# A change to a kernel

A Trainium2 kernel in raw Bass. Each change is traced through the code before it is run; then its result is given, and at the end why.

## The inputs

From the reference program:

~~~python
D_MODEL = 1024
BATCH = 1
SEQ = 128
DEPTH = 1
DEC_BATCH = 1
DEC_SEQ = 1024
PAST_LEN = 128
GRID_W = 64
H_A = 8
DK_A = 128
DV_A = 128
D_QK = H_A * DK_A
D_VA = H_A * DV_A
CHUNK = 64
CONV_K = 4
CONV_PAD_L = 2
D_B = 1024
NB_B = 8
BW_B = D_B // NB_B
LRU_C = 8.0
EPS = 1e-6
OFF_QKV = 2 * D_QK + D_VA
OFF_ZA = OFF_QKV + D_VA
OFF_XB = OFF_ZA + D_B
OFF_ZB = OFF_XB + D_B
IN_COLS = OFF_ZB + 4 * H_A
kernel_name = 'hybrid_gdn_rglru_prefix_diffusion_step'
~~~

The reference program's inputs, by name, type and shape:

~~~text
x_prompt: float32 [1, 128, 1024]
x_sample: float32 [1, 1024, 1024]
state_a_fwd: float32 [1, 1, 8, 128, 128]
state_a_bwd: float32 [1, 1, 8, 128, 128]
state_b_fwd: float32 [1, 1, 1024]
state_b_bwd: float32 [1, 1, 1024]
c: float32 [1, 1024]
c_ctx: float32 [1024]
norm_w: float32 [1, 1024]
w_mod: float32 [1, 1024, 3072]
b_mod: float32 [1, 3072]
w_in: float32 [1, 1024, 6176]
conv_a_w: float32 [1, 4, 3072]
conv_a_b: float32 [1, 3072]
a_log_fwd: float32 [1, 8]
dt_bias_fwd: float32 [1, 8]
a_log_bwd: float32 [1, 8]
dt_bias_bwd: float32 [1, 8]
onorm_a_w: float32 [1, 128]
conv_b_w: float32 [1, 4, 1024]
conv_b_b: float32 [1, 1024]
lru_wa_fwd: float32 [1, 8, 128, 128]
lru_ba_fwd: float32 [1, 1024]
lru_wx_fwd: float32 [1, 8, 128, 128]
lru_bx_fwd: float32 [1, 1024]
lru_lambda_fwd: float32 [1, 1024]
lru_wa_bwd: float32 [1, 8, 128, 128]
lru_ba_bwd: float32 [1, 1024]
lru_wx_bwd: float32 [1, 8, 128, 128]
lru_bx_bwd: float32 [1, 1024]
lru_lambda_bwd: float32 [1, 1024]
w_proj_a: float32 [1, 1024, 1024]
w_proj_b: float32 [1, 1024, 1024]
w_gate: float32 [1, 1024, 2048]
b_gate: float32 [1, 2048]
w_out: float32 [1, 1024, 1024]
final_norm_w: float32 [1024]
~~~

## The kernel

This version passes the check below. Parts that the changes do not touch are left out, as marked.

~~~python
from contextlib import ExitStack
import concourse.bass as bass
import numpy as np
from concourse import mybir
F32 = mybir.dt.float32
F32R = mybir.dt.float32r
ALU = mybir.AluOpType
ACT = mybir.ActivationFunctionType
AX = mybir.AxisListType
P = 128
D = 1024
KT = D // P
H = 8
CTX, LAT = 128, 1024
TOK = CTX + LAT
NT = TOK // P
TG = 3
NG = NT // TG
GW = TG * P
# ... lines 20 to 26 left out
RAW = PAD_L + CTX + GAP + LAT + 1
CONV = RAW - GAP
LAT0 = CTX + GAP
# ... lines 30 to 32 left out
PA_NORM = 120
# ... lines 34 to 46 left out
    out = [r <= c, r >= c, r < c, r > c, r == c, np.ones((P, P))]
    return np.concatenate([np.asarray(m, np.float32) for m in out], axis=1)
M_TRIU, M_TRIL, M_STRIU, M_STRIL, M_ID, M_ONE = 0, 1, 2, 3, 4, 5
NM = M_ONE + 1
class Resident:
    def __init__(self, nc, ctx):
# ... lines 53 to 62 stand in the diff
        self.rate = sb("lru_rate", [P, 2, DIRS, H])
        self.newb = sb("new_state_b_cols", [P, DIRS, H])
    def column(self, kind, h, d, t):
        return self.gates[:, kind, d, h, t:t + 1]
class Shared:
    def __init__(self, nc, ctx):
        sb = lambda name, shape, dt=F32: ctx.enter_context(nc.sbuf_tensor(name, shape, dt))
        self.wst = sb("w", [P, 2, KT, P])
        with (nc.sbuf_tensor("w_mod_third", [P, 3, D], F32) as self.third,
              nc.sbuf_tensor("b_mod_third", [P, D // 4], F32) as self.third_b,
              nc.sbuf_tensor("mod_third", [P, D // 4], F32) as self.third_row):
# ... lines 74 to 80 left out
        with nc.sbuf_tensor("o_w_hi4", [P, D], F32R) as self.hi4, nc.sbuf_tensor("o_w_lo4", [P, D], F32R) as self.lo4:
# ... lines 82 to 113 left out
def front_stage(nc, R, A, oa, rows, decay_rows, gate_rows, W):
    with ExitStack() as ctx:
# ... lines 116 to 120 left out
        B = 32
        Q = P // B
        BB = B * B
        wst, whi, wlo, dt = W.wst[:, 0], W.whi, W.wlo, W.dt
        R.gates = sb("gates", [P, 5, DIRS, H, NT])
# ... lines 126 to 136 left out
        with nc.sbuf_tensor("wg_hl", [P, KT, 8 * H], F32R) as wghl:
            pass
        wghi, wglo = wghl[:, :, 0:4 * H], wghl[:, :, 4 * H:8 * H]
        qg = sb("d_qg", [P, DIRS, NT, P])
        flat_of = lambda v: v[:, :, :].rearrange("p t c -> p (t c)")
        hf = flat_of(umat).rearrange("p (a c) -> p a c", a=2)
# ... lines 143 to 145 left out
        wg = kqf[:, 640 + TOK:896 + TOK].rearrange("p (k n) -> p k n", k=KT)
# ... lines 147 to 167 left out
        gain = sb("gain", [P, 2, KT])
        shift = sb("shift", [P, 2, KT])
# ... lines 170 to 180 left out
        root = sb("d_root", [P, NT])
# ... lines 182 to 195 left out
        spans = lambda g: ((PAD_L, 0, CTX), (PAD_L + LAT0, CTX, GW)) if g == 0 else ((PAD_L + GAP + g * GW, 0, GW),)
# ... lines 197 to 202 left out
        rc = (slice(0, 3 * B), slice(B, P))
        S = {n: sem("d_" + n) for n in (
            "w_in", "w_hi", "w_lo",  "proj_mm", "proj_out", "clear", "taps", "tap0", "silu", "sq_q", "ssq_mm", "ssq",
            "kt", "ssk", "kn", "ssk4", "nc", "root", "kk", "u", "bf", "bb", "bin", "uz", "x_set", "t1", "t2",
            "w1d", "w1p", "w2c", "w2p", "w_lod", "tz", "vt_mm", "vt", "kq_mm", "kqt", "mt", "mt_out", "it", "it_out", "eg_in0", "eg_in1",
# ... lines 208 to 214 stand in the diff
        w_in = A["w_in"][0].rearrange("(k p) n -> p k n", p=P)
        conv_a = A["conv_a_w"][0].rearrange("a (r p) -> (a r) p", p=P)
        row1 = lambda name: A[name][0].rearrange("(r p) -> r p", p=P)
        bcast = lambda name: A[name].broadcast_to([P, H])
        sources = [
# ... lines 220 to 240 left out
        S.update(xc_hi=S["x_rstd"], xc_lo=S["x_n"], gw_hi=S["x_t"], gw_lo=S["x_e"])
# ... lines 242 to 263 left out
            return (3 - level) * B if d == 0 else level * B
        def back_at(level, d, p):
            return (back_row(level, d) + p * (2 if level == 3 else 1 if d else 3) * B) % P
        def back_parts(level):
            return ((0, NT),) if level == 1 else ((0, 5), (5, NT))
        def mod_rows(i):
# ... lines 270 to 277 stand in the diff
            return slice(n * B, n * B + 2)
        def mt_bank(n):
            return bank[(0, 1, 3)[n % NG]]
        def front_sync(sp):
            def load(j):
                if j:
# ... lines 284 to 298 left out
            def x_load(t):
# ... lines 300 to 302 left out
                sp.dma_start(R.xin[:, t, :], src).then_inc(S[f"x{t % NX}"], 16)
            def mod_load(n):
                half_, k = divmod(n, KT)
                if n >= NW:
                    sp.wait_ge(S[f"wm{n % NW}"], 16 * (n // NW))
                if n >= NOWN:
                    sp.wait_ge(S["mod_k"], KT)
                src = A["w_mod"][0, k * P:(k + 1) * P, 0:2 * D].rearrange("p (a c) -> p a c", a=2)
                sp.dma_start(wmod[n].rearrange("p (a c) -> p a c", a=2), src[:, :, half_ * 512:(half_ + 1) * 512]
# ... lines 312 to 350 left out
            def third_in(k):
                if k == 3:
                    sp.wait_ge(S["taps"], 3 * H)
# ... lines 354 to 422 left out
        def front_gpsimd(pool):
# ... lines 424 to 438 left out
            def low(j):
                pool.wait_ge(S["w_hi"], j + 1)
                pool.tensor_tensor(wlo[:, j % 2], wst[:, :, :], whi[:, j % 2].bitcast(F32),
                                   ALU.subtract).then_inc(S["w_lo"], 1)
# ... lines 443 to 460 left out
            pool.wait_ge(S["mod_k"], 4)
# ... lines 462 to 464 left out
            pool.wait_ge(S["mod_k"], KT)
# ... lines 466 to 470 left out
            for h in range(H):
# ... lines 472 to 474 left out
                pool.tensor_tensor(root[:, :], ssk4[:, :], half[:, 1, :], ALU.pow).then_inc(S["root"], 1)
                pool.wait_ge(S["root"], 2 * h + 1)
                pool.tensor_scalar(root[:, :], root[:, :], -1.0, None, ALU.mult).then_inc(S["root"], 1)
# ... lines 478 to 521 left out
        def front_scalar(act):
            def high(j):
                act.wait_ge(S["w_in"], 16 * j + 16)
                if j >= 2:
                    act.wait_ge(S["proj_mm"], (j - 1) * NG)
                act.activation(whi[:, j % 2], wst[:, :, :], ACT.Copy).then_inc(S["w_hi"], 1)
# ... lines 528 to 537 left out
            def next_key(h, g):
                if g == 0:
                    act.wait_ge(S["taps"], order(h, 1) + 1)
# ... lines 541 to 544 left out
            def next_value(h, g):
                if g == 0:
                    act.wait_ge(S["taps"], 3 * h + 3)
# ... lines 548 to 557 left out
            def z_out(h, g):
                if g == 0:
                    if h < H - 1:
                        act.wait_ge(S["taps"], 3 * h + 4)
# ... lines 562 to 564 left out
            def first_tap(h, s):
# ... lines 566 to 575 left out
                act.activation(dst, src[:, 0:CONV], ACT.Identity, scale=par(0), bias=par(4)).then_inc(S["tap0"], 1)
            def silu(h, s):
                act.wait_ge(S["taps"], order(h, s) + 1)
                dst = (k2[:, h % 2, :], v2[:, :], q2[:, :])[s]
                act.activation(dst, dst, ACT.Silu).then_inc(S["silu"], 1)
            def silu_value(h, part):
# ... lines 582 to 584 left out
                else:
                    act.wait_ge(S["taps"], order(h, 1) + 1)
# ... lines 587 to 592 left out
            def decays(h, n):
                d, t = divmod(n, NT)
                act.wait_ge(S["dsel"], h * DIRS + d + 1)
                act.activation(dt[:, n, :], dt[:, n, :], ACT.Exp, scale=-1.0, bias=R.column(G_NEGCUM, h, d, t)
# ... lines 597 to 605 left out
            def branch_scale(h):
                act.wait_ge(S["ro"], h + 1)
                for t in range(NT):
                    src = kacc[:, 0, :] if t == 0 else bank[(t - 1) // 4][:, (t - 1) % 4 * P:((t - 1) % 4 + 1) * P]
                    act.activation(kacc[:, t, :], src, ACT.Copy, scale=ro[:, t:t + 1]).then_inc(S["kacc"], 1)
            def z_silu(h):
                act.wait_ge(S["proj_out"], (block_of(h, 3) + 1) * NG)
                z = row_of(h, 3)[:, PAD_L:PAD_L + CONV]
                act.activation(z, z, ACT.Silu).then_inc(S["z2"], 1)
            act.dma_start(R.ident[:, :], A["consts"][:, M_ID * P:(M_ID + 1) * P + 1]).then_inc(S["ident_in"], 16)
            act.wait_ge(S["c_done"], 1)
            act.activation(sct[:, :], craw[:, :, :].rearrange("p a k -> p (a k)"), ACT.Tanh, scale=0.5
                           ).then_inc(S["sil_c_t"], 1)
            def normalise(t):
                act.wait_ge(S["x_rstd"], t + 1)
                if t >= 2:
                    act.wait_ge(S["x_t"], t - 1)
                act.activation(xn[t % 2], R.xin[:, t, :], ACT.Copy, scale=rstd[:, t:t + 1]).then_inc(S["x_n"], 1)
            for t in range(NT):
# ... lines 625 to 627 left out
                act.activation(xsq, R.xin[:, t, :], ACT.Square, accum_out=ss[:, t:t + 1]).then_inc(S["x_sq"], 1)
                if t:
                    normalise(t - 1)
            normalise(NT - 1)
            high(0)
            act.wait_ge(S["wg_in"], 16)
            act.activation(wghi, wg, ACT.Copy).then_inc(S["wg_hi"], 1)
# ... lines 635 to 650 stand in the diff
            latent_rows(1)
            act.wait_ge(S["h_fa"], 1)
# ... lines 653 to 664 stand in the diff
                act.activation(gfeat[:, g * GW:(g + 1) * GW], bank[5 + g][0:8 * H, 0:GW], ACT.Copy).then_inc(S["g_row"], 1)
            act.wait_ge(S["clear"], 5)
            for g in range(NG):
                act.wait_ge(S["proj_mm"], g + 1)
                for at, lo, hi in spans(g):
                    ins = act.activation(row_of(-1, 0)[:, at:at + hi - lo], bank[2 + g][:, lo:hi], ACT.Copy)
                ins.then_inc(S["proj_out"], 1)
            high(2)
            evac(1, 0, row_of(-1, 2))
            act.wait_ge(S["gates_raw"], 1)
            act.activation(gu, gt, ACT.Exp, scale=-1.0).then_inc(S["act_exp"], 1)
            act.activation(ea[:, :, :], alog[:, :, :], ACT.Exp).then_inc(S["act_exp"], 1)
            act.wait_ge(S["gates_raw"], 2)
            act.activation(lu[:, :], lr[:, :], ACT.Exp, scale=-1.0).then_inc(S["act_exp"], 1)
            act.wait_ge(S["dve_w"], 2)
            act.activation(gl, gw, ACT.Ln).then_inc(S["act_ln"], 1)
            act.activation(ll[:, :], lw[:, :], ACT.Ln).then_inc(S["act_ln"], 1)
            for d in range(DIRS):
                act.activation(R.gates[:, G_BETA, d].rearrange("p h t -> p t h"),
                               graw[:, :, (2 * d + 1) * H:(2 * d + 2) * H], ACT.Tanh, scale=0.5).then_inc(S["act_th"], 1)
# ... lines 685 to 688 left out
            act.activation(flat(G_NEGCUM), bank[2][:, 0:NI * H], ACT.Copy, scale=-1.0).then_inc(S["cum_exp"], 1)
# ... lines 690 to 694 left out
            high(3)
# ... lines 696 to 702 left out
            for h in range(H):
# ... lines 704 to 730 left out
                for b in range(Q):
                    bs = slice(b * B, (b + 1) * B)
                    act.activation(temp[bs, :].rearrange("p (b n) -> p n b", n=B)[:, NT:NI, :], umat[bs, NT:NI, bs],
                                   ACT.Copy).then_inc(S["bb"], 1)
                if h:
                    branch_scale(h - 1)
                def values(g):
                    act.wait_ge(S["vt_mm"], h * NG + g + 1)
                    act.wait_ge(S["root"], 2 * h + 2)
                    for t in range(TG * g, TG * (g + 1)):
                        mm = act.activation(vt[:, t, :], bank[(4, 5, 2)[g]][:, t % TG * P:(t % TG + 1) * P], ACT.Copy,
                                            scale=root[:, t:t + 1])
# ... lines 743 to 762 left out
                if last:
                    act.wait_ge(S["gl_mm"], KT)
                    act.activation(W.third_row[:, :], bank[3][:, 0:D // 4], ACT.Copy).then_inc(S["gl_row"], 1)
# ... lines 766 to 786 left out
                def back_out(level):
                    width = level * B
                    for p, (t0, t1) in reversed(tuple(enumerate(back_parts(level)))):
                        for d in range(DIRS if level < 3 else 1):
# ... lines 791 to 794 left out
                            act.activation((w1, w2)[d][row0:row0 + B, d * NT + t0:d * NT + t1, col:col + width],
                                           back_bank(level, d, p)[at:at + B, 0:(t1 - t0) * width].rearrange(
                                               "p (t c) -> p t c", c=width), ACT.Copy).then_inc(S["it_out"], 1)
# ... lines 798 to 801 left out
                for s in range(STEPS):
# ... lines 803 to 812 left out
                    if s == 0:
                        for d in range(DIRS):
# ... lines 815 to 817 left out
                            act.activation(state0[:, d, :], bank[2 + 2 * d][:, P:2 * P], ACT.Copy).then_inc(S["st0"], 1)
                        act.wait_ge(S["ov"], (h * STEPS + 1) * DIRS)
                        act.activation(kacc[:, 0, :], bank[0][:, 0:P], ACT.Copy).then_inc(S["o0"], 1)
# ... lines 821 to 836 left out
                    elif last and s == 2:
                        act.wait_ge(S["xtaps"], 1)
                        act.activation(W.xch, W.xc, ACT.Copy).then_inc(S["xc_hi"], 1)
                    elif last and s == 3:
                        act.wait_ge(W.sems["gw_in"], 64)
                        act.activation(W.gwh[:, :, :], W.gw[:, :, :], ACT.Copy).then_inc(S["gw_hi"], 1)
# ... lines 843 to 849 left out
        def front_tensor(pe):
            ident = R.ident[:, 0:P]
            ones = R.ident[:, P:P + 1]
            def project(j, g, ks=range(KT)):
# ... lines 854 to 859 left out
                ts = slice(g * GW, (g + 1) * GW)
                for k in ks:
                    mm = split_product(pe, proj_bank(gi)[:, 0:GW], whi[:, j % 2, k, :], wlo[:, j % 2, k, :],
                                       R.hhi[:, k, ts], R.hlo[:, k, ts], k, k == KT - 1)
# ... lines 864 to 874 left out
            pe.transpose(bank[4][:, 0:2 * KT], crow, R.ident[0:2 * KT, 0:2 * KT]).then_inc(S["c_t"], 1)
            for half_ in range(2):
                for j in range(2):
                    keep_busy(pe, bank[half_][:, j * P:(j + 1) * P], ident, 4)
# ... lines 879 to 881 left out
            def modulate(n):
                half_, k = divmod(n, KT)
                pe.wait_ge(S[f"wm{n % NW}"], 16 * (n // NW + 1))
                for i in range(Q):
                    mm = pe.matmul(bank[half_][mod_rows(i), 0:256], sc[:, :, k], wmod[n][:, i * 256:(i + 1) * 256],
                                   start=(k == 0), stop=(k == KT - 1))
                mm.then_inc(S["mod_k"], 1)
            def turn_x(n):
                if n >= 2:
                    pe.wait_ge(S["x_e"], n - 1)
# ... lines 892 to 894 left out
                                      xn[n % 2][:, k * P:(k + 1) * P], ident)
                mm.then_inc(S["x_t"], 1)
            def turn_columns(half_):
                pe.wait_ge(S["mod_row"], half_ + 1)
                for j in range(2):
                    mm = pe.transpose(mod_bank(half_)[:, j * P:(j + 1) * P], modrow[:, half_, j * P:(j + 1) * P], ident)
# ... lines 901 to 907 stand in the diff
                for g in range(NG):
# ... lines 909 to 916 stand in the diff
                        mm.then_inc(S["proj_mm"], 1)
                for g in range(NG):
                    ts = slice(g * GW, (g + 1) * GW)
                    mm = pe.matmul(bank[5 + g][0:8 * H, 0:GW], wghl[:, k, :], R.hlo[:, k, ts], start=False,
                                   stop=(k == KT - 1))
                return mm
# ... lines 923 to 946 left out
            pe.wait_ge(S["x_e"], NT - 1)
# ... lines 948 to 950 left out
            mm.then_inc(S["rows_t"], 1)
# ... lines 952 to 955 left out
            turn_columns(0)
            idle(5)
            low_done(pe, 0)
            pe.wait_ge(S["wg_lo"], 1)
# ... lines 960 to 966 left out
            modulate(11)
            modulate(12)
            modulate(13)
            first_high(2)
            first_low(2)
# ... lines 972 to 978 stand in the diff
                mm = first_low(k)
            mm.then_inc(S["g_mm"], 1)
            project(1, 0)
            pe.wait_ge(S["g_row"], NG)
            for t in range(NT):
                mm = pe.transpose(gate_parts(t), gfeat[:, t * P:(t + 1) * P], R.ident[0:8 * H, 0:8 * H])
            mm.then_inc(S["g_t"], 1)
# ... lines 986 to 997 left out
            pe.wait_ge(S["g_copy"], 1)
# ... lines 999 to 1207 left out
        def front_vector(dve):
            n_own = [0]
            def link(ins):
                n_own[0] += 1
                ins.then_inc(S["own"], 1)
                dve.wait_ge(S["own"], n_own[0])
            def conv(h, s, taps):
# ... lines 1215 to 1217 left out
                for a in taps:
# ... lines 1219 to 1223 left out
                    else:
                        ins = dve.scalar_tensor_tensor(out=dst, in0=src[:, a:a + CONV], scalar=par(a),
# ... lines 1226 to 1228 left out
                    else:
                        ins.then_inc(S["taps"], 1)
            def value_tap(h, a, part):
# ... lines 1232 to 1237 left out
                ins = dve.scalar_tensor_tensor(out=v2[:, c0:c1], in0=row_of(h - 1, 1)[:, a + c0:a + c1], scalar=par,
                                               in1=v2[:, c0:c1], op0=ALU.mult, op1=ALU.add)
                ins.then_inc(S["taps" if a == TAPS - 1 and part == NTHIRD - 1 else "vtap"], 1)
            def lru_tap(a):
# ... lines 1242 to 1246 left out
                else:
                    dve.wait_ge(S["tap_x"], a)
                    ins = dve.scalar_tensor_tensor(out=W.xc, in0=rows[:, 0, a:a + CONV], scalar=par(a), in1=W.xc,
# ... lines 1250 to 1256 left out
            def branch_out(h, g):
                dve.wait_ge(S["z2"], h + 1)
                dve.wait_ge(S["ot"], h * NG + g + 1)
                for at, lo, hi in spans(g):
                    dve.scalar_tensor_tensor(out=cc[:, g * GW + lo:g * GW + hi], in0=bank[(3, 0, 1)[g]][:, lo:hi],
                                             scalar=R.par[:, PB_ONORM:PB_ONORM + 1], in1=row_of(h, 3)[:, at:at + hi - lo],
                                             op0=ALU.mult, op1=ALU.mult).then_inc(S["fin"], 1)
            def low(j):
                dve.wait_ge(S["w_hi"], j + 1)
                dve.tensor_tensor(wlo[:, j % 2], wst[:, :, :], whi[:, j % 2].bitcast(F32),
                                  ALU.subtract).then_inc(S["w_lod"], 1)
            dve.wait_ge(S["c_t"], 1)
# ... lines 1269 to 1271 left out
            link(dve.scalar_tensor_tensor(out=sct[:, :], in0=sct[:, :], scalar=1.0,
# ... lines 1273 to 1275 left out
            xt = R.xt
            for t in range(NT):
                dve.wait_ge(S["x_t"], t + 1)
                for half_ in range(2):
                    ins = dve.tensor_copy(xt[:, 4 * half_:4 * half_ + 4, t * P:(t + 1) * P], v3(x_bank(t, half_)[:, :]))
                ins.then_inc(S["x_e"], 1)
            dve.wait_ge(S["rows_t"], 1)
            dve.tensor_copy(R.par[:, :], bank[4][:, 0:3 * P]).then_inc(S["par_done"], 1)
            dve.wait_ge(S["par_done"], 1)
            dve.tensor_scalar(R.par[:, PB + 40:PB + 72], R.par[:, PB + 40:PB + 72], 0.5, None, ALU.mult)
# ... lines 1286 to 1297 stand in the diff
                turned_ = mod_bank(half_)[:, 0:256].rearrange("p (j i r) -> p i j r", j=2, r=B)
# ... lines 1299 to 1321 stand in the diff
                context_rows(k)
                latent_rows(k, slice(CTX, TOK)).then_inc(S["h_f"], 1)
            for half_ in range(2):
                k = 4 * half_
                gain_and_shift(half_)
# ... lines 1327 to 1335 stand in the diff
                low_rows(k + 2)
                low_rows(k + 3)
            conv(0, 0, (0, 1))
            dve.wait_ge(S["g_t"], 1)
            parts = bank[0][:, :].rearrange("p (t n) -> p t n", n=8 * H)
            dve.tensor_copy(graw[:, 0:NT - 1, :], parts[:, :, 0:4 * H])
            link(dve.tensor_copy(graw[:, NT - 1, :], bank[5][:, 0:4 * H]))
            dve.tensor_tensor(graw[:, 0:NT - 1, :], graw[:, 0:NT - 1, :], parts[:, :, 4 * H:8 * H], ALU.add)
            dve.tensor_tensor(graw[:, NT - 1, :], graw[:, NT - 1, :], bank[5][:, 4 * H:8 * H], ALU.add
                              ).then_inc(S["g_copy"], 1)
            dve.wait_ge(S["g_copy"], 1)
            dve.wait_ge(S["small_in"], 16 * len(small))
            for d in range(DIRS):
                ins = dve.tensor_tensor(gx[:, :, d, :], graw[:, :, 2 * d * H:(2 * d + 1) * H],
                                        dtb[:, d, :].unsqueeze(1).broadcast_to([P, NT, H]), ALU.add)
            link(ins)
            gxf = gx.rearrange("p t d h -> p (t d h)")
            lam = R.par[:, PB + 72:PB + 88]
            link(dve.tensor_scalar(gt, gxf, -1.0, None, ALU.mult))
            dve.tensor_tensor(gt, gt, gxf, ALU.max).then_inc(S["gates_raw"], 1)
            link(dve.tensor_scalar(lr[:, :], lam, -1.0, None, ALU.mult))
            dve.tensor_tensor(lr[:, :], lr[:, :], lam, ALU.max).then_inc(S["gates_raw"], 1)
            dve.wait_ge(S["act_exp"], 3)
            dve.tensor_scalar(gw, gu, 1.0, None, ALU.add).then_inc(S["dve_w"], 1)
            dve.tensor_scalar(lw[:, :], lu[:, :], 1.0, None, ALU.add).then_inc(S["dve_w"], 1)
            link(dve.tensor_scalar(ea[:, :, :], ea[:, :, :], -1.0, None, ALU.mult))
            dve.wait_ge(S["dve_w"], 2)
            def softplus(out, u, w, r, ln, xx, sign):
                link(dve.reciprocal(r, w))
                link(dve.tensor_scalar(out, w, -1.0, None, ALU.add))
                link(dve.tensor_tensor(out, u, out, ALU.subtract))
                link(dve.tensor_tensor(out, out, r, ALU.mult))
                dve.wait_ge(S["act_ln"], 2)
                link(dve.tensor_tensor(out, out, ln, ALU.add))
                link(dve.tensor_scalar(r, xx, sign, 0.0, ALU.mult, ALU.max))
                link(dve.tensor_tensor(out, out, r, ALU.add))
            softplus(gt, gu, gw, gr, gl, gxf, 1.0)
            sp_ = gt.rearrange("p (t d h) -> p t d h", t=NT, d=DIRS)
            for d in range(DIRS):
                ins = dve.tensor_tensor(gam[:, d], sp_[:, :, d, :].rearrange("p t h -> p h t"),
# ... lines 1376 to 1391 left out
            def first_value(half):
# ... lines 1393 to 1397 left out
                for a in range(1, TAPS):
                    ins = dve.scalar_tensor_tensor(out=v2[:, c0:c1], in0=row_[:, a + c0:a + c1], scalar=par(a),
# ... lines 1400 to 1402 left out
                    elif half:
                        ins.then_inc(S["taps"], 1)
            first_value(0)
            first_value(1)
            for h in range(H):
# ... lines 1408 to 1419 left out
                for g in range(NG):
                    dve.wait_ge(S["kk"], h * NG + g + 1)
                    for d in range(DIRS):
                        if g == 0:
                            dve.wait_ge(S["dexp"], h * NI + (d + 1) * NT)
                        for t in range(TG * g, TG * (g + 1)):
                            ins = dve.scalar_tensor_tensor(out=umat[:, d * NT + t, :],
# ... lines 1427 to 1432 left out
                for d in range(DIRS):
                    ins = dve.tensor_tensor(nrest[:, d, :], ncol[:, d, :], R.gates[:, G_EXPREST, d, h, :], ALU.mult)
# ... lines 1435 to 1452 left out
                def solve(k):
                    n, m = B - 1 - k, k + 1
                    prod = tmp[:, 0:n * m].rearrange("p (i c) -> p i c", c=m)
                    low_rows = xmat[:, (k + 1) * B:BB].rearrange("p (i c) -> p i c", c=B)[:, :, 0:m]
# ... lines 1457 to 1477 left out
                for g in range(NG):
                    dve.wait_ge(S["kq_mm"], h * NG + g + 1)
                    for d in range(DIRS):
                        ts = slice(d * NT + TG * g, d * NT + TG * (g + 1))
# ... lines 1482 to 1533 left out
            dve.tensor_tensor(W.xcl, W.xc, W.xch.bitcast(F32), ALU.subtract).then_inc(S["xc_lo"], 1)
            dve.wait_ge(S["gw_hi"], NT + 1)
            dve.wait_ge(S["gl_out"], 16 * Q)
            dve.tensor_tensor(W.gwl[:, :, :], W.gw[:, :, :], W.gwh[:, :, :].bitcast(F32), ALU.subtract).then_inc(S["gw_lo"], 1)
# ... lines 1538 to 1541 left out
def tail_stage(nc, R, A, oa, ob, gb, gate_rows, rows, W, F, x1_out):
    with ExitStack() as ctx:
# ... lines 1544 to 1550 left out
        with nc.sbuf_tensor("l_tg", [P, 4, CONV], F32) as tg:
            pass
        xch, xcl, gwh, gwl = W.xch, W.xcl, W.gwh, W.gwl
        m_in = sb("m_in", [P, 2, TOK])
        hi5, lo5 = sb("o_w_hi5", [P, D], F32R), sb("o_w_lo5", [P, D], F32R)
        sb("l_pad", [P, 4 * CONV - 2 * TOK - 2 * D])
        with ExitStack() as early:
            eb = lambda name, shape: early.enter_context(nc.sbuf_tensor(name, shape, F32))
            a = eb("l_a", [P, DIRS, CONV])
            th = eb("l_th", [P, DIRS, CONV])
            z2 = eb("l_z2", [P, TOK])
            zt = eb("l_zt", [P, TOK])
            gst = eb("l_gates", [P, 2, TOK])
# ... lines 1564 to 1566 left out
        sb("o_pad", [P, 2 * DIRS * CONV + 4 * TOK - 2 * NMORE * D])
# ... lines 1568 to 1574 left out
        raw, zraw = rows[:, 0, :], rows[:, 1, 0:TOK]
        NO = 3
        ost = (rows[:, 0, 0:TOK], rows[:, 1, 0:TOK], m_in[:, 1, :])
# ... lines 1578 to 1581 left out
        HALF = D // 2
        GN = 386
        groups = tuple((min(g * GN, CONV - CONV % 2 + 1 - 384) if g == NG - 1 else g * GN, 384 if g == NG - 1 else GN)
                       for g in range(NG))
        NGATE = 4 * NG
        S = {n: sem("t_" + n) for n in (
            "mm", "xz_out", "gate", "gate_t", "fold", "nb", "scaled", "gb_out0", "gb_out1", "o_in0", "o_in1", "o_in2",
# ... lines 1589 to 1597 stand in the diff
            "gate_in": ("c_in", 32), "half": ("g_copy", 1), "y_end": ("act_exp", 3), "ss_end": ("dve_w", 2),
            "fin_end": ("act_ln", 2), "store_end": ("consts_in", 32), "y": ("act_th", DIRS), "ss": ("gates_raw", 3),
            "ms": ("beta", 1), "rs": ("cum_mm", 3), "g_half": ("cum_exp", 4),}
        S.update({n: F[f] for n, (f, _) in reused.items()})
        was = {n: v for n, (_, v) in reused.items()}
        S.update(W.sems)
# ... lines 1604 to 1661 left out
        def tail_sync(sp):
# ... lines 1663 to 1666 left out
            def gate_weights(i):
                sp.wait_ge(S["gw_lo"], was["gw_lo"] + i)
                gate_weights_in(sp, A, W, i)
            def branch_in(n):
                br, k = divmod(n, KT)
                if n == 0:
                    sp.wait_ge(S["oa_store"], 16 * H)
                    sp.wait_ge(S["taps"], was["taps"] + H - 1)
                elif n == 1:
                    sp.wait_ge(S["z2"], was["z2"] + H)
# ... lines 1677 to 1693 left out
            for p in range(FIRST_A):
# ... lines 1695 to 1709 left out
                if p == turn_of[i] + 2:
                    sp.wait_ge(S["out"], was["out"] + 2 * i + 2)
                    sp.dma_start(ob[i * P:(i + 1) * P, :], z2[:, :]).then_inc(S["store"], 16)
# ... lines 1713 to 1763 left out
        def tail_gpsimd(pool):
            pool.wait_ge(F["fin"], H * (NG + 1))
            pool.memset(mhalf[:, :], -0.5).then_inc(S["half"], 1)
            for j, item in enumerate(stream):
                pool.wait_ge(S["w_hi"], was["w_hi"] + j + 1)
                pool.tensor_tensor(wlo_of(item), wst[:, slot(j)], whi_of(item).bitcast(F32),
                                   ALU.subtract).then_inc(S["w_lo"], 1)
# ... lines 1771 to 1782 left out
        def tail_scalar(act):
            def high(item):
                j = place[item]
                act.wait_ge(S[f"w_in{j % 2}"], 16 * (j // 2 + 1))
                if item == 1:
                    act.wait_ge(F["proj_mm"], x1_out)
                elif 2 <= item < NB:
                    act.wait_ge(S["mm"], (item - 1) * NG)
                elif item == NB:
                    act.wait_ge(S["store"], was["store"] + 16 * H)
                    act.wait_ge(S["gb_out0"], 16 * KT // 2)
                    act.wait_ge(S["gb_out1"], 16 * KT // 2)
                elif item >= NB + KT - 2:
                    act.wait_ge(S["mm"], (item - KT + 1) * NG)
                act.activation(whi_of(item), wst[:, slot(j)], ACT.Copy).then_inc(S["w_hi"], 1)
            def evac(p, g):
                kind, i = blocks[p]
                act.wait_ge(S["mm"], p * NG + g + 1)
                if kind == "x":
                    if g == 0:
                        act.wait_ge(S["taps"], was["taps"] + i - 1)
                    evacuate_lru(act, rows, bank_of(p, g), g).then_inc(S["xz_out"], 1)
                elif kind == "z":
                    if g == 0:
                        act.wait_ge(S["z2"], was["z2"] + i)
                    evacuate_lru(act, rows, bank_of(p, g), NG + g).then_inc(S["xz_out"], 1)
                elif kind == "g":
# ... lines 1810 to 1814 left out
                    act.activation(dst, bank_of(p, g)[:, 0:GW], ACT.Tanh, scale=0.5,
                                   bias=R.par[:, at:at + 1]).then_inc(S["gate"], 1)
            def z_tanh(i):
                act.wait_ge(S["z2"], was["z2"] + i)
                if i:
                    act.wait_ge(S["xz_out"], moved(i * 2 * NG))
                act.activation(zt[:, :], zraw, ACT.Tanh, scale=0.5).then_inc(S["z_t"], 1)
            def branch_high(n):
# ... lines 1823 to 1827 left out
                act.activation(R.hhi[:, n % KT, :], ost[n % NO], ACT.Copy).then_inc(S["o_hi"], 1)
            def row_high(i):
                act.wait_ge(S["taps"], was["taps"] + i)
                act.activation(xch, xc, ACT.Copy).then_inc(S["xc_hi"], 1)
            def gate_high(i):
                act.wait_ge(S["taps"], was["taps"] + i)
                act.wait_ge(S["gw_in"], i * 64 + 64)
                act.activation(gwh[:, :, :], gw[:, :, :], ACT.Copy).then_inc(S["gw_hi"], 1)
# ... lines 1836 to 1840 left out
            for i in range(H):
# ... lines 1842 to 1844 left out
                for n in range(NGATE):
# ... lines 1846 to 1849 left out
                    act.activation(tg[:, kind, new:at + width], gate_bank(n)[:, new - at:width], ACT.Tanh, scale=0.5,
                                   bias=par(5 + kind, i)).then_inc(S["gate_t"], 1)
# ... lines 1852 to 1854 left out
                for d in range(DIRS):
                    rate = lambda s: R.rate[:, s, d, i:i + 1]
                    act.activation(a[:, d, :], tg[:, 2 * d, :], ACT.Exp, scale=rate(1), bias=rate(1)).then_inc(S["a"], 1)
# ... lines 1858 to 1861 left out
                    act.activation(th[:, d, :], tg[:, 2 * d, :], ACT.Tanh, scale=rate(0), bias=rate(0)).then_inc(S["th"], 1)
                evac(p0, 0)
                for d in range(DIRS):
                    act.wait_ge(S["a"], was["a"] + i * DIRS + d + 1)
                    act.wait_ge(S["th"], was["th"] + i * DIRS + d + 1)
                    act.activation(tg[:, 2 * d, :], a[:, d, :], ACT.Square).then_inc(S["a2"], 1)
                evac(p0, 1)
                for d in range(DIRS):
                    act.wait_ge(S["m"], was["m"] + i * DIRS + d + 1)
                    act.activation(th[:, d, :], th[:, d, :], ACT.Sqrt, scale=0.25).then_inc(S["root"], 1)
# ... lines 1872 to 1887 left out
            for p in range(FIRST_A, NB):
# ... lines 1889 to 1894 left out
                if p == NB - 1:
                    for k in range(KT - 1):
                        act.wait_ge(S["tile"], was["tile"] + 2 * (KT - 1) + k + 1)
                        act.wait_ge(S["mix"], was["mix"] + (k + 1) * NG)
                        act.activation(R.hhi[:, k, :], mixed[:, k, :], ACT.Copy).then_inc(S["mix_hi"], 1)
# ... lines 1900 to 1903 left out
            act.activation(R.hhi[:, KT - 1, :], mixed[:, KT - 1, :], ACT.Copy).then_inc(S["mix_hi"], 1)
# ... lines 1905 to 1923 left out
        def tail_tensor(pe):
# ... lines 1925 to 1947 left out
            for i in range(H):
                pe.wait_ge(S["xc_lo"], was["xc_lo"] + i + 1)
                pe.wait_ge(S["gw_lo"], was["gw_lo"] + i + 1)
# ... lines 1951 to 1973 left out
            def output(idx, k):
                t, n = divmod(idx, 2)
                ts, ns = slice(t * P, (t + 1) * P), slice(n * HALF, (n + 1) * HALF)
# ... lines 1977 to 1991 left out
        def tail_vector(dve):
            n_own = [0]
            def link(ins):
                n_own[0] += 1
                ins.then_inc(S["own"], 1)
                dve.wait_ge(S["own"], n_own[0])
            def convolve(i):
# ... lines 1999 to 2003 left out
                for k in range(1, TAPS):
                    ins = dve.scalar_tensor_tensor(out=xc, in0=raw[:, k:k + CONV], scalar=par(k, i),
# ... lines 2006 to 2008 left out
                ins.then_inc(S["taps"], 1)
            def z_gate(i):
                dve.wait_ge(S["z_t"], was["z_t"] + i + 1)
# ... lines 2012 to 2015 left out
                dve.scalar_tensor_tensor(out=z2[:, :], in0=zt[:, :], scalar=1.0, in1=zraw, op0=ALU.add,
                                         op1=ALU.mult).then_inc(S["z2"], 1)
            def row_low(i):
                dve.wait_ge(S["xc_hi"], was["xc_hi"] + i + 1)
                dve.tensor_tensor(xcl, xc, xch.bitcast(F32), ALU.subtract).then_inc(S["xc_lo"], 1)
            def gate_low(i):
                dve.wait_ge(S["gw_hi"], was["gw_hi"] + i + 1)
                dve.tensor_tensor(gwl[:, :, :], gw[:, :, :], gwh[:, :, :].bitcast(F32), ALU.subtract).then_inc(S["gw_lo"], 1)
# ... lines 2024 to 2149 left out
        R = Resident(nc, ctx)
# ... lines 2151 to 2200 left out
~~~

## The check

Each version is built for the chip and then run in the instruction-level simulator with its race detector on. The run must end, and the outputs must be finite and agree with the reference within bounds. A version can fail by a data race, a semaphore race, a deadlock, NaN or inf, wrong values, a read of memory that it has not written, or a refusal by the build. The simulator fills memory that was never written with NaN and refuses most reads of bytes that still belong to an earlier tile.

## Change 1, to the kernel above

~~~diff
--- before.py
+++ after.py
@@ -53,10 +53,10 @@
         sb = lambda name, shape, dt=F32: ctx.enter_context(nc.sbuf_tensor(name, shape, dt))
         self.ident = sb("ident", [P, P + 1])
         self.par = sb("par", [P, 3 * P])
-        with nc.sbuf_tensor("xt", [P, KT, TOK], F32) as self.xt:
+        with nc.sbuf_tensor("x_rows", [P, NT, D], F32) as self.xin:
             pass
         self.hhi = sb("h_hi", [P, KT, TOK], F32R)
-        with nc.sbuf_tensor("x_rows", [P, NT, D], F32) as self.xin:
+        with nc.sbuf_tensor("xt", [P, KT, TOK], F32) as self.xt:
             pass
         self.hlo = sb("h_lo", [P, KT, TOK], F32R)
         self.gates = None
@@ -208,7 +208,7 @@
             "qg", "gr_in", "dsel", "dexp", "st_in", "p1", "vnu", "p2", "vk", "vn", "p3", "st", "st0", "ov",
             "consts_in", "rows_in", "small_in", "rows_zero", "c_in", "c_t", "c_done", "sil_c_t", "silu_c", "ident_in", "wm0", "wm1",
             "wm2", "wm3", "x0", "x1", "x2", "x3", "wg_in", "h_fa", "rows_t", "par_done", "mod_k", "mod_row", "mod_t", "mod", "x_sq", "x_ms", "x_rstd", "x_n", "x_t",
-            "x_e", "wg_hi", "wg_lo", "h_f", "h_hi", "h_lo", "g_mm", "g_row", "g_t", "g_copy", "act_exp", "dve_w", "act_ln",
+            "x_e", "wg_hi", "wg_lo", "h_f", "h_hi", "h_lo", "h_first", "g_mm", "g_row", "g_t", "g_copy", "act_exp", "dve_w", "act_ln",
             "act_th", "gates_raw", "beta", "cum_mm", "cum_exp", "dec_t", "dec_copy", "dec_out", "gl_in0", "gl_in1", "gl_in2", "gl_mm",
             "gl_bias", "gl_row", "gl_out", "o0", "osq", "osum", "ro", "kacc", "z2", "ot", "fin", "own", "tap_x", "xtaps", "vtap", "it_dve", "w1c")}
         S["oa_store"], S["st_store"] = W.sems["oa_store"], W.sems["st_store"]
@@ -270,8 +270,10 @@
             return slice(i * B, i * B + 2)
         def mod_bank(half_):
             return bank[(2, 0)[half_]]
-        def rows_done(k, g=NG - 1):
-            return k + (NG - 1) * ((k + 3) // 4) + (g + 1 if k % 4 == 0 else 1)
+        def high_done(k, g=NG - 1):
+            return (NG + 2) * (k // 4) + (g if k % 4 == 0 else k % 4 + NG - 1)
+        def low_rows_done(k, g=NG - 1):
+            return (NG + 3) * (k // 4) + (g + 1 if k % 4 == 0 else k % 4 + NG)
         def gate_parts(t):
             return bank[0][:, t * 8 * H:(t + 1) * 8 * H] if t < NT - 1 else bank[5][:, 0:8 * H]
         def gl_rows(n):
@@ -635,16 +637,18 @@
             act.wait_ge(S["x_sq"], NT)
             def high_rows(k):
                 if k % 4:
-                    act.wait_ge(S["h_f"], rows_done(k))
+                    act.wait_ge(S["h_f"], 3 * (k // 4) + k % 4)
                     act.activation(R.hhi[:, k, :], hf[:, k % 2, :], ACT.Copy).then_inc(S["h_hi"], 1)
                     return
-                for g in range(NG):
+                act.wait_ge(S["x_e"], NT)
+                act.wait_ge(S["mod"], 3 * (k // 4) + 3)
+                for g in range(1, NG):
                     ts = slice(g * GW, (g + 1) * GW)
-                    act.wait_ge(S["h_f"], rows_done(k, g))
-                    act.activation(R.hhi[:, k, ts], hf[:, k % 2, ts], ACT.Copy).then_inc(S["h_hi"], 1)
+                    act.activation(R.hhi[:, k, ts], R.xt[:, k, ts], ACT.Identity, scale=gain[:, 1, k:k + 1],
+                                   bias=shift[:, 1, k:k + 1]).then_inc(S["h_hi"], 1)
             def latent_rows(k):
                 if k >= 2:
-                    act.wait_ge(S["h_lo"], k - 1)
+                    act.wait_ge(S["h_lo"], low_rows_done(k - 2))
                 act.activation(hf[:, k % 2, CTX:TOK], R.xt[:, k, CTX:TOK], ACT.Identity, scale=gain[:, 1, k:k + 1],
                                bias=shift[:, 1, k:k + 1]).then_inc(S["h_fa"], 1)
             high_rows(0)
@@ -653,12 +657,12 @@
             high_rows(1)
             high_rows(2)
             high_rows(3)
+            high(1)
             high_rows(4)
             latent_rows(5)
             act.wait_ge(S["h_fa"], 2)
             high_rows(5)
             high_rows(6)
-            high(1)
             high_rows(7)
             for g in range(NG):
                 act.wait_ge(S["g_mm"], 1)
@@ -901,7 +905,12 @@
                 mm.then_inc(S["mod_t"], 1)
             def first_high(k):
                 for g in range(NG):
-                    pe.wait_ge(S["h_hi"], rows_done(k, g))
+                    if k == 3 and g == NG - 1:
+                        turn_columns(1)
+                    if k % 4 == 0 and g == 0:
+                        pe.wait_ge(S["h_first"], 2 * (k // 4) + 1)
+                    else:
+                        pe.wait_ge(S["h_hi"], high_done(k, g))
                     ts = slice(g * GW, (g + 1) * GW)
                     pe.matmul(bank[2 + g][:, 0:GW], whi[:, 0, k, :], R.hhi[:, k, ts], start=(k == 0), stop=False)
                     pe.matmul(bank[2 + g][:, 0:GW], wlo[:, 0, k, :], R.hhi[:, k, ts], start=False, stop=False)
@@ -909,8 +918,8 @@
                     ts = slice(g * GW, (g + 1) * GW)
                     pe.matmul(bank[5 + g][0:8 * H, 0:GW], wghl[:, k, :], R.hhi[:, k, ts], start=(k == 0), stop=False)
             def first_low(k):
-                pe.wait_ge(S["h_lo"], k + 1)
                 for g in range(NG):
+                    pe.wait_ge(S["h_lo"], low_rows_done(k, g))
                     ts = slice(g * GW, (g + 1) * GW)
                     mm = pe.matmul(bank[2 + g][:, 0:GW], whi[:, 0, k, :], R.hlo[:, k, ts], start=False, stop=(k == KT - 1))
                     if k == KT - 1:
@@ -972,7 +981,6 @@
             modulate(14)
             modulate(15)
             first_high(3)
-            turn_columns(1)
             first_low(3)
             for k in range(4, KT):
                 first_high(k)
@@ -1286,12 +1294,13 @@
             dve.tensor_scalar(R.par[:, B_SCALE:B_SCALE + KT], R.par[:, B_SCALE:B_SCALE + KT], 1.0, None, ALU.add)
             link(dve.tensor_scalar(R.par[:, PB_GATE:PB_GATE + 16], R.par[:, PB_GATE:PB_GATE + 16], 0.5, None,
                                    ALU.mult))
-            dve.wait_ge(S["wg_hi"], 1)
-            dve.tensor_tensor(wglo, wg, wghi.bitcast(F32), ALU.subtract).then_inc(S["wg_lo"], 1)
             def gain_and_shift(half_):
                 k0, k1 = 4 * half_, 4 * half_ + 4
                 dve.wait_ge(S["mod_k"], (half_ + 1) * KT)
                 dve.tensor_copy(modrow[:, half_, :], bank[half_][:, 0:256]).then_inc(S["mod_row"], 1)
+                if half_ == 0:
+                    dve.wait_ge(S["wg_hi"], 1)
+                    dve.tensor_tensor(wglo, wg, wghi.bitcast(F32), ALU.subtract).then_inc(S["wg_lo"], 1)
                 per_k = lambda v: v[:, :, k0:k1].rearrange("p a (i j) -> p i j a", j=2)
                 par_k = lambda at: R.par[:, at + k0:at + k1].rearrange("p (i j) -> p i j", j=2).unsqueeze(3).broadcast_to(
                     [P, 2, 2, 2])
@@ -1299,23 +1308,34 @@
                 dve.wait_ge(S["mod_t"], half_ + 1)
                 dve.tensor_tensor(per_k(gain), turned_[:, 2:4, :, 0:2], par_k(B_SCALE), ALU.add).then_inc(S["mod"], 1)
                 dve.tensor_tensor(per_k(shift), turned_[:, 0:2, :, 0:2], par_k(B_SHIFT), ALU.add).then_inc(S["mod"], 1)
-                dve.wait_ge(S["mod"], 2 * half_ + 2)
-                link(dve.tensor_tensor(per_k(gain), per_k(gain), par_k(PA_NORM), ALU.mult))
+                dve.wait_ge(S["mod"], 3 * half_ + 2)
+                dve.tensor_tensor(per_k(gain), per_k(gain), par_k(PA_NORM), ALU.mult).then_inc(S["mod"], 1)
+                dve.wait_ge(S["mod"], 3 * half_ + 3)
             def context_rows(k):
                 if k >= 2:
-                    dve.wait_ge(S["h_lo"], k - 1)
+                    dve.wait_ge(S["h_lo"], low_rows_done(k - 2))
                 return dve.tensor_scalar(hf[:, k % 2, 0:CTX], xt[:, k, 0:CTX], gain[:, 0, k:k + 1], shift[:, 0, k:k + 1],
                                          ALU.mult, ALU.add)
             def latent_rows(k, ts):
                 return dve.tensor_scalar(hf[:, k % 2, ts], xt[:, k, ts], gain[:, 1, k:k + 1], shift[:, 1, k:k + 1],
                                          ALU.mult, ALU.add)
-            def rows_by_groups(k):
+            def first_rows(k):
+                dve.tensor_scalar(R.hhi[:, k, 0:CTX], xt[:, k, 0:CTX], gain[:, 0, k:k + 1], shift[:, 0, k:k + 1],
+                                  ALU.mult, ALU.add)
+                dve.tensor_scalar(R.hhi[:, k, CTX:GW], xt[:, k, CTX:GW], gain[:, 1, k:k + 1], shift[:, 1, k:k + 1],
+                                  ALU.mult, ALU.add).then_inc(S["h_first"], 1)
                 context_rows(k)
-                latent_rows(k, slice(CTX, GW)).then_inc(S["h_f"], 1)
-                for g in range(1, NG):
-                    latent_rows(k, slice(g * GW, (g + 1) * GW)).then_inc(S["h_f"], 1)
+                latent_rows(k, slice(CTX, TOK)).then_inc(S["h_first"], 1)
+            def first_low_rows(k):
+                dve.wait_ge(S["h_first"], 2 * (k // 4) + 2)
+                for g in range(NG):
+                    ts = slice(g * GW, (g + 1) * GW)
+                    if g:
+                        dve.wait_ge(S["h_hi"], high_done(k, g))
+                    dve.tensor_tensor(R.hlo[:, k, ts], hf[:, k % 2, ts], R.hhi[:, k, ts].bitcast(F32), ALU.subtract
+                                      ).then_inc(S["h_lo"], 1)
             def low_rows(k):
-                dve.wait_ge(S["h_hi"], rows_done(k))
+                dve.wait_ge(S["h_hi"], high_done(k))
                 dve.tensor_tensor(R.hlo[:, k, :], hf[:, k % 2, :], R.hhi[:, k, :].bitcast(F32), ALU.subtract
                                   ).then_inc(S["h_lo"], 1)
             def whole_rows(k):
@@ -1327,9 +1347,9 @@
                 if half_ == 0:
                     dve.wait_ge(S["x_e"], NT)
                     dve.wait_ge(S["x_sq"], NT)
-                rows_by_groups(k)
+                first_rows(k)
                 context_rows(k + 1).then_inc(S["h_f"], 1)
-                low_rows(k)
+                first_low_rows(k)
                 whole_rows(k + 2)
                 low_rows(k + 1)
                 whole_rows(k + 3)
@@ -1589,9 +1609,9 @@
             "x_in0", "x_in1", "store0", "store1", "gate_mm", "o_mm", "own", "fin")}
         reused = {
             "w_hi": ("x_sq", NT), "w_lo": ("x_ms", NT), "xc_hi": ("x_rstd", NT), "xc_lo": ("x_n", NT),
-            "gw_hi": ("x_t", NT), "gw_lo": ("x_e", NT), "taps": ("h_f", KT + 4), "z_t": ("h_hi", KT + 4),
-            "z2": ("h_lo", KT), "a": ("mod_k", 2 * KT), "th": ("mod_row", 2), "a2": ("h_fa", 2),
-            "m": ("mod_t", 2), "root": ("mod", 4), "p": ("rows_t", 1), "b": ("par_done", 1), "scan": ("c_t", 1),
+            "gw_hi": ("x_t", NT), "gw_lo": ("x_e", NT), "taps": ("h_f", KT - 2), "z_t": ("h_hi", KT + 2),
+            "z2": ("h_lo", KT + 4), "a": ("mod_k", 2 * KT), "th": ("mod_row", 2), "a2": ("h_fa", 2),
+            "m": ("mod_t", 2), "root": ("mod", 6), "p": ("rows_t", 1), "b": ("par_done", 1), "scan": ("c_t", 1),
             "states": ("c_done", 1), "out": ("sil_c_t", 1), "store": ("ident_in", 16), "nb_t": ("silu_c", 1),
             "nb_out": ("wg_in", 16), "gb_in": ("dec_out", 16), "o_hi": ("rows_zero", 1), "o_lo": ("wg_hi", 1),
             "tile": ("wg_lo", 1), "mix": ("g_mm", 1), "mix_hi": ("g_row", NG), "mix_lo": ("g_t", 1),
~~~

### Trace

1. Hunks in order.
- Resident: `x_rows` and `xt` trade places. `x_rows` now shares bytes with `h_hi`, and `xt` with `h_lo`.
- Semaphore list: `h_first` is added.
- `rows_done` becomes `high_done` and `low_rows_done`.
- Scalar: `high_rows(k)` for k%4==0 computes groups 1 and 2 straight from `R.xt`. `latent_rows` gets a new `h_lo` count. `high(1)` moves up.
- Tensor: `first_high` gets new waits and takes in `turn_columns(1)` at k=3, g=2. `first_low` waits per group.
- Vector: the `wglo` subtract moves after `mod_row`. `mod` gets a third increment. `first_rows` and `first_low_rows` are new.
- Tail: the starting values of `taps`, `z_t`, `z2` and `root` change.

2. Sizes. `xt` is 8·1152·4 = 36864 bytes per partition and `x_rows` is 9·1024·4 = 36864. `h_hi` and `h_lo` are also 36864 each. The swap is byte-exact and nothing after it moves. `h_lo[k]` lies on the same bytes as `xt[k]`. `h_hi` spreads over the x rows, so any write to it needs every row to be finished.

3. Can `h_hi` be written while `x_rows` is still read? The readers are Scalar's Square (`x_sq`) and `normalise` (`x_n`). Vector waits `x_e` NT and `x_sq` NT before `first_rows(0)`. `x_e` = 9 needs all nine transposes, each made from an `xn` that `normalise` has finished. Scalar waits `x_sq` NT, and `high_rows(0)` waits `x_e` NT. Both writers are covered. Later rows follow behind these waits.

4. Can `h_lo[k]` overwrite `xt[k]` before a reader ends?
- k=0: Vector reads all of row 0 in `first_rows`, the last read under `h_first` = 2. Scalar reads groups 1 and 2. `first_low_rows` waits `h_first` ≥ 2, then for g=1 `h_hi` ≥ 1 and for g=2 `h_hi` ≥ 2. Group 0 has no Scalar reader.
- k=1: Scalar's `latent_rows(1)` reads `xt[1]` and waits `h_fa` 1. Then `high_rows(1)` raises `h_hi` to 3, and `low_rows(1)` waits `high_done(1)` = 0+1+2 = 3. Vector's own `context_rows(1)` ends before `h_f` 1, on which that Scalar copy waits.
- k=2 and k=3: Vector's reads end before `h_f` 2 and 3, which precede `h_hi` 4 and 5.
- k=4: `high_done(4,1)` = 5+1 = 6 and `high_done(4,2)` = 7; `h_first` ≥ 4.
- k=5: `h_fa` 2 precedes `h_hi` 8.
- Every row is closed.

5. Counts.
- `h_hi` per half is 2+1+1+1 = 5 = NG+2, total 10 = KT+2.
- `h_lo` per half is 3+3 = 6 = NG+3, total 12 = KT+4.
- `h_f` per half is 3 (rows k+1, k+2, k+3), total 6 = KT−2.
- `mod` is 3 per half, total 6.
- All four match the `reused` table. In the front stage each of these semaphores has one incrementing engine, in queue order. `high_rows(1..3)` wait `h_f` 1, 2, 3 and `high_rows(5..7)` wait 4, 5, 6, matching Vector's order of production.

6. `hf` slot reuse.
- `whole_rows(2)` rewrites slot 0 after `low_rows_done(0)` = 3, the last read by `first_low_rows(0)`. Scalar no longer reads slot 0 for k=0.
- `whole_rows(3)` waits `low_rows_done(1)` = 4, issued just before it. Scalar's read in `high_rows(1)` is covered by `low_rows(1)`'s `h_hi` wait.
- `first_rows(4)` reaches `context_rows(4)`, which waits `low_rows_done(2)` = 5. `context_rows(5)` and Scalar's `latent_rows(5)` wait `low_rows_done(3)` = 6.
- No slot is taken early and no wait points at a later Vector instruction.

7. Gain and shift. Scalar now reads them under `mod` ≥ 3, the final multiply by `par_k(PA_NORM)`. The shift add was increment 2. For the second half the wait is 6. Vector itself waits 3·half+3, which replaces the old `link`. `n_own` is counted at build time, so one fewer link shifts nothing printed.

8. Tensor operands. `first_high(0)` g=0 waits `h_first` 1, after both group-0 writes. g=1 and g=2 wait `h_hi` 1 and 2. k=4 g=0 waits `h_first` 3. `first_low` waits 1, 2, 3 for k=0, then 4, 5, 6, then 7, 8, 9 for k=4. The gate matmuls come after the group waits.

9. Bank 2 holds the turned columns of half 0, and `first_high(0)` writes bank 2 with start. `h_first` 1 comes on Vector after the gain and shift reads of `turned_` and their `mod` waits, so the overwrite is ordered.

10. `turn_columns(1)` inside `first_high(3)` writes bank 0, while the open groups sit in banks 2 to 7. `first_mm` clearing works per bank, so nothing open is cleared; the Trainium skill's "PSUM — Partial Sum Buffer" page limits the zero region to the bank written. Does it deadlock? It waits `mod_row` 2, which needs `mod_k` 16 (`modulate(15)` is earlier on the queue) and Vector past `low_rows(3)`. That needs `h_hi` 5, hence `h_f` 3, and no later Tensor instruction. Scalar's `high_rows(3)` needs none either. `mod_t` 2 then frees Vector.

11. `wglo`. Vector waits `wg_hi` 1 after raising `mod_row` 1. Tensor's `wg_lo` wait stands after `turn_columns(0)`, which needs only `mod_row`. Scalar raises `wg_hi` before its `mod` wait. No cycle.

12. `high(1)` moves ahead of `high_rows(4)`. It waits `w_in` 32; with j=1 there is no `proj_mm` wait. It writes `whi[:, 1]`, while the first block reads `whi[:, 0]`. Can `w_in` 32 depend on later Scalar work? The `load` body and the sync order are left out. Printed mod loads wait only on `wm` and `mod_k`, and modulations up to 15 precede `first_high(3)`, needing at most `h_hi` 4. The `wmod` placement is also left out, so it cannot be checked whether it uses slot 1.

13. Arithmetic. For group 0, `h_hi` and `hf` come from the same Vector operations. For groups 1 and 2, Scalar's fused affine may differ from Vector's in a last bit, but the low part is `hf - hhi`, which absorbs the difference. Vector writing an F32R output matches its existing writes to `R.hlo`. The per-partition scale and bias operands are legal for ACTIVATE.

14. `h_first` adds one semaphore. The printed front list has about 130 names and the tail reuses many. The exact total cannot be formed.

15. Weighing. The riskiest new access is `h_lo` written over `xt` while Scalar still reads it. It is closed by `dve.wait_ge(S["h_hi"], high_done(k, g))`, with `h_first` for group 0. The x-row overlap is closed by `x_e` and `x_sq`. The left-out load order around `high(1)` remains the main uncertainty. The forecast is that the version passes.

Verdict before the run: it passes the check (chance of passing: 83 in 100).

### Result

The version passed the check. It also gave the right result on a Trainium2 chip.

## Why change 1 passed

A near version failed with a data race:

~~~text
RaceCondition: Single-core race (core 0)
READ(xt) without proper synchronization with prior op WRITE(h_hi) which is DVE instruction #31, but this READ is only synchronized with DVE instructions through #30.
Prior Instruction I-14876 : DVE TensorScalarPtr wait:S[d_x_sq]>=9 out=[dt.float32r@h_hi_set:[[9216, 128], [1, 128]]] in=[dt.float32@xt_set:[[9216, 128], [1, 128]], dt.float32@gain_set:[[16, 128], [1, 1]], dt.float32@shift_set:[[16, 128], [1, 1]]] op0=AluOpType.mult reverse0=False op1=AluOpType.add reverse1=False apply_transpose=False is_tensor_scalar_addr=False is_scalar_tensor_tensor=False is_tensor_tensor_scan=False negate_second_output=False 
[cut]
~~~

From that version to this one:

~~~diff
--- before.py
+++ after.py
@@ -54,8 +54,8 @@
         self.ident = sb("ident", [P, P + 1])
         self.par = sb("par", [P, 3 * P])
-        with nc.sbuf_tensor("xt", [P, KT, TOK], F32) as self.xt:
+        with nc.sbuf_tensor("x_rows", [P, NT, D], F32) as self.xin:
             pass
         self.hhi = sb("h_hi", [P, KT, TOK], F32R)
-        with nc.sbuf_tensor("x_rows", [P, NT, D], F32) as self.xin:
+        with nc.sbuf_tensor("xt", [P, KT, TOK], F32) as self.xt:
             pass
         self.hlo = sb("h_lo", [P, KT, TOK], F32R)
@@ -1612,5 +1612,5 @@
             "gw_hi": ("x_t", NT), "gw_lo": ("x_e", NT), "taps": ("h_f", KT - 2), "z_t": ("h_hi", KT + 2),
             "z2": ("h_lo", KT + 4), "a": ("mod_k", 2 * KT), "th": ("mod_row", 2), "a2": ("h_fa", 2),
-            "m": ("mod_t", 2), "root": ("mod", 4), "p": ("rows_t", 1), "b": ("par_done", 1), "scan": ("c_t", 1),
+            "m": ("mod_t", 2), "root": ("mod", 6), "p": ("rows_t", 1), "b": ("par_done", 1), "scan": ("c_t", 1),
             "states": ("c_done", 1), "out": ("sil_c_t", 1), "store": ("ident_in", 16), "nb_t": ("silu_c", 1),
             "nb_out": ("wg_in", 16), "gb_in": ("dec_out", 16), "o_hi": ("rows_zero", 1), "o_lo": ("wg_hi", 1),
~~~

The bytes of each row of x must be read for the last time before high or low parts land on them. In `first_rows(k)` Vector writes `R.hhi[:, k, 0:CTX]` and afterwards `context_rows(k)` reads `xt[:, k, 0:CTX]` again.

In the near version `xt` lay on the bytes of `h_hi`. The message names the write of `h_hi`, 128 columns, as DVE #31. The reader is cut; it is likely `context_rows(0)`, whose source was already overwritten. So a wait alone would not have restored the value.

Here `h_hi` lies on `x_rows`, dead after `dve.wait_ge(S["x_e"], NT)` and `dve.wait_ge(S["x_sq"], NT)`, with Scalar's waits on the same two semaphores.

`xt` now lies under `h_lo`, first written in `first_low_rows`. That waits `h_first` 2, past Vector's last read of row 0. For groups 1 and 2 it waits `h_hi` 1 and 2, Scalar's direct reads of `R.xt`. `low_rows` waits `high_done(k)`, for example 3 for row 1 and 8 for row 5.

The near version also differs in the starting value of `root`. `mod` ends at 6, so 6 is right and 4 was stale. The message does not concern it, and its effect alone was not run. The deciding rule comes from the code's placement and the message.

The trace in hindsight. The forecast was right. Step 4 decided it, with step 3 for the x rows. A false statement, step 2: "any write to it needs every row to be finished". `h_hi` row 0 spans 1152·4 = 4608 bytes and covers only x row 0 (4096 bytes) and 512 bytes of row 1; the code waits for all nine anyway. Steps 12 and 14 rested on left-out lines: the load order around `high(1)`, where `wmod` lies, and the semaphore total. The pass settles these for this build, and the chip run gave the right result. The trace did not note that the old placement would break `first_rows`.

To carry over. When a stage begins writing its result straight into a buffer and then rereads the source, check which tensor shares those bytes, and that the last reader of the bytes overwritten, on every engine, is awaited before the overwrite.
